# A change to a kernel

A Trainium2 kernel in raw Bass. Each change is traced through the code before it is run; then its result is given, and at the end why.

## The inputs

From the reference program:

~~~python
D_MODEL = 1024
BATCH = 1
SEQ = 256
DEPTH = 1
DEC_BATCH = 8
DEC_SEQ = 8
PAST_LEN = 2048
PAGE_SIZE = 128
DN_HEADS = 8
DN_DK = 128
DN_DV = 128
DN_CONV = 4
DN_CHUNK = 64
GM_WIDTH = 1024
GM_GROUPS = 8
GM_CHUNK = 128
N_EXPERTS = 32
TOP_K = 4
D_EXPERT = 1024
SWIGLU_LIMIT = 7.0
SWIGLU_ALPHA = 1.702
MOE_BLOCK = 128
PLE_DIM = 256
EPS = 1e-6
QK_W = DN_HEADS * DN_DK
V_W = DN_HEADS * DN_DV
QKV_W = 2 * QK_W + V_W
IN_SIZES = (QKV_W, DN_HEADS, DN_HEADS, V_W, GM_WIDTH, GM_WIDTH, D_MODEL, D_MODEL)
IN_COLS = sum(IN_SIZES)
kernel_name = 'hybrid_gdn_chunkmlp_moe_step'
~~~

The reference program's inputs, by name, type and shape:

~~~text
x_prompt: float32 [1, 256, 1024]
x_sample: float32 [8, 8, 1024]
state_delta: float32 [1, 8, 8, 128, 128]
state_conv: float32 [1, 8, 3, 3072]
p_prompt: float32 [1, 1, 256, 256]
p_sample: float32 [1, 8, 8, 256]
norm1_g: float32 [1, 1024]
w_in: float32 [1, 1024, 8208]
conv_w: float32 [1, 4, 3072]
a_log: float32 [1, 8]
dt_bias: float32 [1, 8]
dn_norm_g: float32 [1, 128]
w_proj_a: float32 [1, 1024, 1024]
gm_ln_g: float32 [1, 1024]
gm_ln_b: float32 [1, 1024]
gm_ws: float32 [1, 8, 128, 128]
gm_bs: float32 [1, 8, 128]
w_proj_b: float32 [1, 1024, 1024]
w_out: float32 [1, 1024, 1024]
norm2_g: float32 [1, 1024]
router_w: float32 [1, 1024, 32]
router_b: float32 [1, 32]
moe_w1: float32 [1, 32, 1024, 2048]
moe_b1: float32 [1, 32, 2048]
moe_w2: float32 [1, 32, 1024, 1024]
moe_b2: float32 [1, 32, 1024]
norm3_g: float32 [1, 1024]
ple_w: float32 [1, 256, 1024]
ple_gate_w: float32 [1, 1024, 1024]
final_norm_g: float32 [1024]
~~~

## The kernel

This version passes the check below. Parts that the changes do not touch are left out, as marked.

~~~python
from contextlib import ExitStack
import numpy as np
import concourse.bass as bass
from concourse import mybir
F32 = mybir.dt.float32
BF16 = mybir.dt.bfloat16
I32 = mybir.dt.int32
U32 = mybir.dt.uint32
ALU = mybir.AluOpType
ACT = mybir.ActivationFunctionType
AX = mybir.AxisListType
P = 128
D = 1024
KD = D // P
SEQ, DB, DS = 256, 8, 8
TOK = SEQ + DB * DS
TILES = ((0, 128), (128, 128), (256, 64))
# ... lines 18 to 22 left out
NE, TOPK = 32, 4
SLOTS = 64
MAXB = NE + TOK * TOPK // SLOTS
PLE = 256
EPS = 1e-6
LIMIT, ALPHA = 7.0, 1.702
# ... lines 29 to 60 left out
def hybrid_layer(nc, t):
    ctx = ExitStack()
    with ctx:
        sems = {}
        def sem(name):
            if name not in sems:
                sems[name] = ctx.enter_context(nc.semaphore(name))
            return sems[name]
        arena_words = 53000
        arena = ctx.enter_context(nc.sbuf_tensor("arena", [P, arena_words], F32))
# ... lines 71 to 89 left out
        x_at = region(3 * D)
# ... lines 91 to 97 left out
        def cst(name, rows=P, cols=None):
            at, n = CONST[name]
            return arena[0:rows, cst_at + at:cst_at + at + (n if cols is None else cols)]
        ident = cst("ident")
        slots = [view(a, KD, 512) for a in slot_at]
# ... lines 103 to 135 left out
        GR, S, S0x = [heads(big_at + i * 1024) for i in range(3)]
# ... lines 137 to 183 left out
        def moe(*dims):
            n = int(np.prod(dims))
            if mo[0] < big_at and mo[0] + n > v_at:
                mo[0] = big_at
            v = view(mo[0], *dims) if len(dims) > 1 else arena[:, mo[0]:mo[0] + n]
            mo[0] += n
            assert mo[0] <= small_at
            return v
        h2T = moe(KD, TOK)
        h2 = moe(3, D)
        rw = moe(KD, NE)
        rbias = moe(NE)
        b12 = moe(D + 2 * D)
        b12c = arena[:, v_at:v_at + 3 * D // 2].bitcast(BF16)
        b12s = arena[:, v_at + 3 * D // 2:v_at + 3 * D].bitcast(BF16)
# ... lines 199 to 204 left out
        mask = moe(3, NE)
        gmat = moe(3, NE)
        pos = moe(3, NE)
        etmp = moe(3, NE)
        chosen = moe(3 * TOPK * NE)
        chosen_g = moe(3 * TOPK * NE)
        logitT = moe(TOK)
        posT = moe(TOK)
        gmT = moe(TOK)
        cnt = moe(16)
        Eb = moe(SLOTS)
        Eb3 = moe(SLOTS // 2).bitcast(BF16)
        Eb3f = moe(SLOTS)
        posb = moe(3, SLOTS)
# ... lines 219 to 227 stand in the diff
        g_sb, u_sb, s_sb, a_sb = moe(512), moe(512), moe(512), moe(512)
        actT = moe(4, P)
        y_sb = moe(512)
        fng = view(slot_at[uslot3], D)
# ... lines 232 to 243 stand in the diff
            return ps[:, b:b + 2, :].rearrange("p a (h c) -> p (a h) c", c=P)[:, :, 0:n]
        G01, G23, G45 = (lambda n=P: pair(2, n)), (lambda n=P: pair(4, n)), (lambda n=P: pair(6, n))
        def blocks64(bank):
            return ps[:, bank, :].rearrange("p (h c) -> p h c", c=HB)
# ... lines 248 to 278 left out
        before = [len([c for c in range(NCH) if c % FRONT_SLOTS == s]) for s in range(6)]
        uslot = [(u + 2) % 6 for u in range(6)]
        class Chain:
# ... lines 282 to 286 left out
            def wait(self):
                self.eng.wait_ge(self.s, self.n)
            def link(self, ins):
                self(ins)
                self.wait()
        block = ctx.enter_context(nc.Block())
        @block.sync
        def _(sp):
            sp.dma_start(x[:, 0:2, :], t["x_prompt"][0].rearrange("(a p) d -> p a d", p=P)).then_inc(sem("x_in"), 16)
            sp.dma_start(x[0:64, 2, :], t["x_sample"].rearrange("b s d -> (b s) d")).then_inc(sem("x_in"), 16)
            sp.dma_start(arena[:, cst_at:cst_at + NCONST], t["consts"]).then_inc(sem("consts_in"), 16)
# ... lines 298 to 303 left out
            for c in range(FRONT_SLOTS):
                sp.dma_start(slots[c], chunk_src[c]).then_inc(landed[c], 16)
# ... lines 306 to 309 left out
            def chunk(c):
                sp.wait_ge(proj_done, free_at[c - FRONT_SLOTS])
                sp.dma_start(slots[c % FRONT_SLOTS], chunk_src[c]).then_inc(landed[c % FRONT_SLOTS], 16)
# ... lines 313 to 316 left out
            for h in range(H):
# ... lines 318 to 328 left out
                sp.dma_start(lng, t["gm_ln_g"].broadcast_to([P, D])).then_inc(sem("mlp_in"), 16)
                sp.dma_start(lnb, t["gm_ln_b"].broadcast_to([P, D])).then_inc(sem("mlp_in"), 16)
# ... lines 331 to 336 left out
            sp.dma_start(b12[0:NE, 0:2 * D], t["moe_b1"][0]).then_inc(sem("router_in"), 16)
            sp.dma_start(b12[0:NE, 2 * D:3 * D], t["moe_b2"][0]).then_inc(sem("router_in"), 16)
# ... lines 339 to 359 left out
            sp.wait_ge(sem("tables_ready"), 1)
# ... lines 361 to 370 left out
            nb = sp.value_load(tab[0:1, 96 + NE - 1:96 + NE], min_val=1, max_val=MAXB)
            for c in range(2):
                sp.wait_ge(used[uslot[c]], nb)
                sp.dma_start(slots[uslot[c]], wg[:, :, c * 512:(c + 1) * 512]).then_inc(landed[uslot[c]], 16)
            sp.wait_ge(used[uslot[2]], nb)
            sp.dma_start(slots[uslot[2]].rearrange("p k n -> p (k n)")[:, 0:2048].rearrange("p (k n) -> p k n", k=2),
                         t["ple_w"][0].rearrange("(k p) n -> p k n", p=P)).then_inc(landed[uslot[2]], 16)
            sp.wait_ge(used[uslot[3]], nb)
            sp.dma_start(ptok[:, 0:2, :], t["p_prompt"][0, 0].rearrange("(a p) d -> p a d", p=P)).then_inc(sem("ple_in"), 16)
            sp.dma_start(ptok[0:64, 2, :], t["p_sample"][0].rearrange("b s d -> (b s) d")).then_inc(sem("ple_in"), 16)
            sp.dma_start(fng, t["final_norm_g"].rearrange("(a d) -> a d", a=1).broadcast_to([P, D])).then_inc(sem("ple_in"), 16)
# ... lines 382 to 388 left out
        def _(pool):
# ... lines 390 to 466 left out
            part0, part1 = b12s[0:NE, :], b12c[0:NE, :]
            link = lambda ins, n: (ins.then_inc(sem("bias_chain"), 1), pool.wait_ge(sem("bias_chain"), n))
            link(pool.tensor_copy(part0, b12[0:NE, :]), 1)
            link(pool.tensor_tensor(b12[0:NE, :], b12[0:NE, :], part0, ALU.subtract), 2)
            link(pool.tensor_copy(part1, b12[0:NE, :]), 3)
            pool.dma_start(b12s[32:64, :], part1).then_inc(sem("bias_moved"), 16)
            link(pool.tensor_tensor(b12[0:NE, :], b12[0:NE, :], part1, ALU.subtract), 4)
# ... lines 474 to 479 stand in the diff
                return pe.matmul(out, lhsT, rhs, start=first, stop=last, skip_group_check=True)
            pe.wait_ge(sem("consts_in"), 16)
            pe.wait_ge(sem("rows_loaded"), 16 * 6)
            pe.transpose(pj[1][:, 0:121], rows_in[0:121, :], ident[0:121, 0:121]).then_inc(sem("rows_turned"), 1)
            for g in range(6):
                for i in range(4):
                    f = 4 * g + i
                    m = pe.transpose(ps[:, 2 + g, 24 * i:24 * i + 24], sc_rows[0:24, f * P:(f + 1) * P], ident[0:24, 0:24])
# ... lines 488 to 504 left out
            def rows(n, c, tt, lhs, ks=range(KD)):
# ... lines 506 to 520 left out
            for n in range(FT):
                features(n, n // 4, n % 4, hT)
                m = n - 3
                if 0 <= m < 2 * H:
# ... lines 525 to 529 left out
                    mm(ps[:, 2 + m % 6, 0:TOK], cst("ones"), sq[m % 2], True, True).then_inc(sem("sumsq_done"), 1)
# ... lines 531 to 543 left out
            def fill(halves=2):
                for _ in range(halves):
                    n, part = divmod(filled[0], 2)
# ... lines 547 to 719 left out
            for i in range(8):
                features(N_YB + i, C_PB + i // 4, i % 4, uT)
            pe.wait_ge(sem("merged"), KD)
# ... lines 723 to 736 stand in the diff
                for tt, (t0, tn) in enumerate(TILES[:2]):
                    m = pe.transpose(h2T_bank(k)[:, t0:t0 + tn], h2[0:tn, tt, k * P:(k + 1) * P], ident)
                m.then_inc(sem("hT_done"), 1)
# ... lines 740 to 743 left out
            for k in range(KD):
                m = pe.transpose(ps[:, 6, 64 * k:64 * k + 64], h2[0:64, 2, k * P:(k + 1) * P], ident[0:64, 0:64])
# ... lines 746 to 748 left out
                m = mm(ps[0:NE, 7, SEQ:TOK], rw[:, k, :], h2T[:, k, SEQ:TOK], k == 0, k == KD - 1)
            m.then_inc(sem("logits_done"), 1)
            pe.wait_ge(sem("logitT_ready"), 1)
# ... lines 752 to 762 stand in the diff
            pe.wait_ge(sem("blocks_ready"), 1)
            mm(ps[0:NE, 4, 8:9], cst("tri", NE, NE), cnt[0:NE, 4:5], True, True).then_inc(sem("through_done"), 1)
# ... lines 765 to 773 stand in the diff
                mm(ps[0:tn, 7, SLOTS * tt:SLOTS * tt + SLOTS], posT[0:NE, t0:t0 + tn], Eb[0:NE, :], True, True)
# ... lines 775 to 829 stand in the diff
                for u in range(4, 6):
                    s = uslot[u]
                    w = slots[s].rearrange("p k n -> p (k n)").rearrange("p (k n) -> p k n", k=4)
                    pe.wait_ge(landed[s], e * 16 + 16 * (before[s] + 1))
# ... lines 834 to 867 stand in the diff
                tt = min(n // 2, 2)
                t0, tn = TILES[tt]
                for k in range(kn):
                    if tt < 2:
                        m = mm(ps[:, bank, :], lhsT[:, k, t0:t0 + tn], weights(k, n % 2), k == 0, k == kn - 1)
                    else:
                        for g in range(2):
                            m = mm(ps[64 * g:64 * g + 64, bank, :], lhsT[:, k, t0:t0 + tn], weights(k, g), k == 0, k == kn - 1)
                return m
            def turn_h3(ks):
                pe.wait_ge(sem("xn_ready"), 9)
                for k in ks:
                    if k >= 3:
                        odd = (k - 3) % 2
                        pe.wait_ge(sem(("hT_ready", "hT_odd_ready")[odd]), KD + odd + (k - 3) // 2 + 1)
                    for tt, (t0, tn) in enumerate(TILES):
# ... lines 884 to 893 stand in the diff
            pe.wait_ge(sem("hT_ready"), KD + KD // 2)
            pe.wait_ge(sem("hT_odd_ready"), KD + 1 + KD // 2)
            for half in range(2):
                pe.wait_ge(landed[uslot[half]], 16 * (before[uslot[half]] + NE + 1))
# ... lines 898 to 904 stand in the diff
            ACTF = nc.scalar.activation
            def rms(tt, squares):
                tn = TILES[tt][1]
                ch.link(ACTF(squares[0:tn], x[0:tn, tt, :], ACT.Square, accum_out=ssq[0:tn, tt:tt + 1]))
                ACTF(rstd[0:tn, tt:tt + 1], ssq[0:tn, tt:tt + 1], ACT.Sqrt, bias=eps_col[0:tn], scale=1.0 / D).then_inc(sem("rms_ready"), 1)
# ... lines 910 to 915 left out
            for k in range(0, KD, 2):
                act.wait_ge(sem("hT_done"), k + 1)
                ACTF(hT[:, k, :], pj[k % 2][:, 0:TOK], ACT.Copy, scale=g1[:, k:k + 1]).then_inc(sem("hT_ready"), 1)
            def silu_part(n):
# ... lines 920 to 922 left out
                ACTF(sg[n % 2][:, 0:CW], cv[n % 2][:, 0:CW], ACT.Sigmoid).then_inc(sem("sig_done"), 1)
            act.wait_ge(sem("pool_zeroed"), 3)
            for n in range(FT):
# ... lines 926 to 931 left out
                ACTF(zpad[n % 3][:, 3:3 + SEQ], pj[n % 2][:, 0:SEQ], ACT.Copy).then_inc(bank_free[n % 2], 1)
# ... lines 933 to 935 left out
                if 0 <= m < 2 * H:
                    act.wait_ge(sem("sumsq_done"), m + 1)
                    ACTF(rs[:, m, :], ps[:, 2 + m % 6, 0:TOK], ACT.Copy).then_inc(sem("ln_done"), 1)
# ... lines 939 to 948 left out
            def keep(halves=2):
                for _ in range(halves):
                    n, part = divmod(left[0], 2)
# ... lines 952 to 955 left out
                    if N_V <= n < N_MA:
# ... lines 957 to 961 left out
                        else:
                            for g in range(2):
                                c0 = 512 * half + 256 * g
                                m = ACTF(vtok[0:64, 2, c0:c0 + 256], pj[n % 2][64 * g:64 * g + 64, 0:256], ACT.Copy)
                        m.then_inc(bank_free[n % 2], 1)
                    else:
                        dst = gateT if n < N_U else uT if n < N_V else maT if n < N_MB else mbT
                        i = (n - N_GATE) % 8 if n < N_V else (n - N_MA) % 8
                        ACTF(dst[:, i, :], pj[n % 2][:, 0:TOK], ACT.Copy).then_inc(bank_free[n % 2], 1)
            ch(ACTF(rs, rs, ACT.Ln, bias=cst("eps")))
            keep()
            ch.wait()
            ACTF(rs[:, 0:H], rs[:, 0:H], ACT.Exp, bias=cst("qscale"), scale=-0.5).then_inc(sem("rs_ready"), 1)
# ... lines 975 to 982 left out
            for tt, (t0, tn) in enumerate(TILES):
# ... lines 984 to 999 left out
                for lev in range(LEVELS[tt]):
                    i = L0 + lev
                    if lev == 6:
# ... lines 1003 to 1006 left out
                        ACTF(Wd[64:128], blocks64(6)[64:128], ACT.Copy).then_inc(sem("W_ready"), 1)
                    elif lev:
                        act.wait_ge(sem("W_done"), i + 1)
                        ACTF(Wd[0:tn], blocks64(6)[0:tn], ACT.Copy).then_inc(sem("W_ready"), 1)
# ... lines 1011 to 1014 left out
                if tt < 2:
                    act.wait_ge(sem("r_done"), tt + 1)
                    ACTF(r[0:tn], G45()[0:tn], ACT.Copy).then_inc(sem("r_ready"), 1)
# ... lines 1018 to 1026 left out
                ACTF(W[0:tn], G01()[0:tn], ACT.Copy).then_inc(sem("u_ready"), 1)
                keep(4)
                act.wait_ge(sem("sumsq_done"), 2 * H + tt + 1)
                ACTF(rT[:, :, 0:tn], G01(tn), ACT.Ln, bias=cst("eps"), scale=1.0 / P).then_inc(sem("ln_done"), 1)
# ... lines 1031 to 1043 left out
            ACTF(sgm, gateT, ACT.Sigmoid).then_inc(sem("branch_sig_ready"), 1)
            spread_u(3)
            keep()
            ACTF(maT, maT, ACT.Sigmoid).then_inc(sem("branch_sig_ready"), 1)
# ... lines 1048 to 1053 left out
            ACTF(mbT, mbT, ACT.Sigmoid).then_inc(sem("branch_sig_ready"), 1)
# ... lines 1055 to 1057 left out
            ACTF(mrs, mvar, ACT.Sqrt, bias=cst("eps"), scale=1.0 / D).then_inc(sem("ln_std_ready"), 1)
            def turned(ks):
                for k in ks:
                    act.wait_ge(sem("hT_done"), KD + k // 2 * 2 + 2)
                    ACTF(h2T[:, k, 0:SEQ], h2T_bank(k), ACT.Copy, scale=g2[:, k:k + 1]).then_inc(sem("hT_ready"), 1)
            for tt in range(3):
                if tt == 2:
                    turned((0, 1))
                evacuated(act, N_WO + 3 + tt)
                rms(tt, h2[:, tt, :])
            turned((4, 5))
            act.wait_ge(sem("top_ready"), 1)
# ... lines 1070 to 1077 stand in the diff
                act.wait_ge(sem("glu_gate_ready"), b + 1)
# ... lines 1079 to 1094 stand in the diff
                ACTF(h3T[:, k, :], ps[:, H3_BANKS[k % 3], 0:TOK], ACT.Copy, scale=g3[:, k:k + 1]).then_inc(sem("hT_ready"), 1)
            for n in range(5):
# ... lines 1097 to 1103 stand in the diff
                    rms(tt, h2[:, tt, :])
        @block.vector
        def _(dve):
            ch = Chain(dve, sem("dve_chain"))
            TT, TS, STT = dve.tensor_tensor, dve.tensor_scalar, dve.scalar_tensor_tensor
            def over_heads(ap, rows, n):
                return ap.rearrange("p (a c) -> p a c", a=1).broadcast_to([rows, H, n])
# ... lines 1111 to 1114 left out
            def normalise(k, tt, dst):
# ... lines 1116 to 1118 left out
                TS(dst[0:tn, tt, :], x[0:tn, tt, :], rstd[0:tn, tt:tt + 1], None, ALU.mult).then_inc(sem("xn_ready"), 1)
# ... lines 1120 to 1125 left out
            for k in range(1, KD, 2):
                dve.wait_ge(sem("hT_done"), k + 1)
                TS(hT[:, k, :], pj[k % 2][:, 0:TOK], g1[:, k:k + 1], None, ALU.mult).then_inc(sem("hT_odd_ready"), 1)
# ... lines 1129 to 1139 left out
            for n in range(FT):
# ... lines 1141 to 1148 left out
                STT(a, z[:, TAPS - 1:TAPS - 1 + CW], g_conv[:, TAPS - 1, n:n + 1], a, ALU.mult, ALU.add).then_inc(sem("conv_done"), 1)
# ... lines 1150 to 1158 left out
            ch.wait()
# ... lines 1160 to 1182 left out
            TT(dcol, gce[:, :, 8:16], gce[:, :, 0:8], ALU.subtract).then_inc(sem("gce_ready"), 1)
            for tt, (t0, tn) in enumerate(TILES):
# ... lines 1185 to 1216 left out
                for lev in range(LEVELS[tt]):
                    i = L0 + lev
                    last = lev == LEVELS[tt] - 1
                    if lev == 0:
                        dve.wait_ge(sem("Al_ready"), masks_before(tt) + 1)
                        dve.wait_ge(sem("W_done"), i + 1)
                        TT(XTd[0:tn], over_heads(cst("ident64", tn), tn, HB), Al[0][0:tn], ALU.subtract).then_inc(sem("XT_ready"), 1)
                        TT(Xd[0:tn], over_heads(cst("ident64", tn), tn, HB), blocks64(6)[0:tn], ALU.subtract).then_inc(sem("X_ready"), 1)
                    elif lev == 6:
                        dve.wait_ge(sem("DT_done"), i - tt)
                        TS(XT[0:64, :, HB:], blocks64(4)[0:64], -1.0, None, ALU.mult).then_inc(sem("XT_ready"), 1)
                    else:
                        if not last:
                            dve.wait_ge(sem("D_done"), i - 2 * tt)
                            dve.wait_ge(sem("X_ready"), i - tt)
                            TT(Xd[0:tn], Xd[0:tn], blocks64(2)[0:tn], ALU.subtract).then_inc(sem("X_ready"), 1)
                        dve.wait_ge(sem("DT_done"), i - tt)
                        dve.wait_ge(sem("XT_ready"), i)
                        TT(XTd[0:tn], XTd[0:tn], blocks64(4)[0:tn], ALU.subtract).then_inc(sem("XT_ready"), 1)
# ... lines 1236 to 1238 left out
                elif tt == 1:
                    dve.wait_ge(sem("kS_done"), 1)
                    ch.link(TT(rT[:, :, 0:tn], G01(tn), GR[:, :, 0:tn], ALU.mult))
                    TT(rT[:, :, 0:tn], vT, rT[:, :, 0:tn], ALU.subtract).then_inc(sem("rT_ready"), 1)
                    dve.tensor_copy(qS[:, :, 0:tn], G23(tn)).then_inc(sem("qS_ready"), 1)
                else:
                    dve.wait_ge(sem("r_done"), 3)
                    for h in range(H):
# ... lines 1247 to 1252 left out
                        STT(r[0:64, h, :], r[0:64, h, :], kdec[0:64, h:h + 1], G45()[0:64, h, :], ALU.mult, ALU.add).then_inc(sem("r_ready"), 1)
# ... lines 1254 to 1263 left out
                dve.nop().then_inc(sem("o_ready"), 1)
# ... lines 1265 to 1281 left out
            for h in range(H):
# ... lines 1283 to 1286 left out
                bank = [6, 4][h % 2]
                TT(S0[h % 4].rearrange("p b v -> p (b v)"), S0[h % 4].rearrange("p b v -> p (b v)"),
                   ps[:, bank:bank + 2, :].rearrange("p a c -> p (a c)"), ALU.add).then_inc(sem("S0_new"), 1)
# ... lines 1290 to 1300 left out
            for tt, (t0, tn) in enumerate(TILES):
                TS(vtok[0:tn, tt, :], vtok[0:tn, tt, :], msum[0:tn, tt:tt + 1], None, ALU.subtract).then_inc(sem("vc_ready"), 1)
            def norm_v(tt):
# ... lines 1304 to 1310 left out
                TT(vtok[0:tn, tt, :], vtok[0:tn, tt, :], lnb[0:tn], ALU.add).then_inc(sem("vnorm_ready"), 1)
# ... lines 1312 to 1318 left out
            TT(WT, G01(), over_heads(cst("tri"), P, P), ALU.mult).then_inc(sem("WT_ready"), 1)
            TT(WT8[0:64], G23(64)[0:64], over_heads(cst("tri8", 64, 64), 64, 64), ALU.mult).then_inc(sem("WT_ready"), 1)
# ... lines 1321 to 1341 left out
            for i in range(8):
# ... lines 1343 to 1351 left out
                TT(mixT[:, i, :], mixT[:, i, :], tmp, ALU.add).then_inc(sem("merged"), 1)
# ... lines 1353 to 1355 left out
            for half in range(2):
                for tt, (t0, tn) in enumerate(TILES):
                    n = N_WO + 3 * half + tt
                    dve.wait_ge(proj_done, n + 1)
                    if tt < 2:
                        xa = x[:, tt, 512 * half:512 * half + 512]
                        TT(xa, xa, pj[n % 2], ALU.add).then_inc(bank_free[n % 2], 1)
                    else:
# ... lines 1364 to 1366 left out
                        TT(xa, xa, pj[n % 2][0:64, 0:256], ALU.add).then_inc(bank_free[n % 2], 1)
                    if half and tt < 2:
                        normalise(2, tt, h2)
            def turned(ks):
                for k in ks:
                    dve.wait_ge(sem("hT_done"), KD + k // 2 * 2 + 2)
                    TS(h2T[:, k, 0:SEQ], h2T_bank(k), g2[:, k:k + 1], None, ALU.mult).then_inc(sem("hT_odd_ready"), 1)
            turned((2, 3, 6))
            normalise(2, 2, h2)
            turned((7,))
# ... lines 1377 to 1386 stand in the diff
            dve.wait_ge(sem("router_in"), 16 * 4)
            ex = cst("expert")
            dve.wait_ge(sem("logits_done"), 1)
            dve.tensor_copy(logitT[0:NE], ps[0:NE, 7, 0:TOK]).then_inc(sem("logitT_ready"), 1)
            dve.wait_ge(sem("logits_done"), 2)
            ch.wait()
            ch(TT(logit[0:64, 2, :], ps[0:64, 6, 2 * NE:3 * NE], rbias[0:64], ALU.add))
# ... lines 1394 to 1397 left out
            ch.wait()
            TT(gates[:, :, 0:TOPK], top8[:, :, 0:TOPK], top8[:, :, 0:1].broadcast_to([P, 3, TOPK]), ALU.subtract).then_inc(sem("top_ready"), 1)
            for tt in range(3):
                ch(dve.max_index(idx8[:, tt, :].bitcast(U32), top8[:, tt, :], logit[:, tt, :]))
            ch.wait()
# ... lines 1403 to 1407 left out
            dve.tensor_reduce(mask, choices(chosen).rearrange("p t k e -> p t e k"), AX.X, ALU.add).then_inc(sem("mask_ready"), 1)
# ... lines 1409 to 1414 left out
            ch.link(dve.tensor_reduce(gmat, choices(chosen_g).rearrange("p t k e -> p t e k"), AX.X, ALU.add))
# ... lines 1416 to 1419 left out
            ch.link(TS(cnt[q, 0:4], cst("thr", NE), cnt[q, 8:9], None, ALU.is_lt))
            ch.link(dve.tensor_reduce(cnt[q, 9:10], cnt[q, 0:4], AX.X, ALU.add))
            TS(cnt[q, 4:5], cnt[q, 9:10], 1.0, None, ALU.add).then_inc(sem("blocks_ready"), 1)
# ... lines 1423 to 1431 stand in the diff
            ch.link(TT(cnt[q, 6:7], cnt[q, 5:6], cnt[q, 4:5], ALU.subtract))
            ch.link(TS(cnt[q, 7:8], cnt[q, 6:7], float(SLOTS), None, ALU.mult))
            ch.link(TS(Eb3f[q], cst("block", NE), cnt[q, 5:6], None, ALU.is_lt))
            ch.link(STT(Eb[q], cst("block", NE), cnt[q, 6:7], Eb3f[q], ALU.is_ge, ALU.mult))
            for i in range(3):
                m = dve.tensor_copy(Eb3[32 * i:32 * i + 32, :], Eb[q])
                ch(m)
            ch.wait()
# ... lines 1440 to 1446 stand in the diff
                ch(STT(posb[R, tt, :], cst("block", tn), -float(SLOTS), ps[R, 7, SLOTS * tt:SLOTS * tt + SLOTS], ALU.mult, ALU.add))
                ch(dve.tensor_copy(gateb[R, tt, :], ps[R, 7, 256 + SLOTS * tt:256 + SLOTS * tt + SLOTS]))
# ... lines 1449 to 1462 stand in the diff
                for tt, (t0, tn) in enumerate(TILES):
# ... lines 1464 to 1488 stand in the diff
                dve.wait_ge(sem("hT_done"), 2 * KD + 1 + k + 1)
                TS(h3T[:, k, :], ps[:, H3_BANKS[k % 3], 0:TOK], g3[:, k:k + 1], None, ALU.mult).then_inc(sem("hT_odd_ready"), 1)
            for n in range(5):
                tt = min(n // 2, 2)
                tn = TILES[tt][1]
                dve.wait_ge(sem("ple_sig_ready"), n + 1)
                dve.wait_ge(sem("ple_done"), n + 1)
                s_ = [g_sb, u_sb][n % 2]
                ch.link(TT(s_, s_, ps[:, PLE_BANKS[n], :], ALU.mult))
                if tt < 2:
                    xa = x[:, tt, 512 * (n % 2):512 * (n % 2) + 512]
                    TT(xa, xa, s_, ALU.add).then_inc(sem("ple_added"), 1)
                else:
# ... lines 1502 to 1504 left out
                    TT(xb, xb, ple_moved, ALU.add).then_inc(sem("ple_added"), 1)
# ... lines 1506 to 1531 left out
~~~

## The check

Each version is built for the chip and then run in the instruction-level simulator with its race detector on. The run must end, and the outputs must be finite and agree with the reference within bounds. A version can fail by a data race, a semaphore race, a deadlock, NaN or inf, wrong values, a read of memory that it has not written, or a refusal by the build. The simulator fills memory that was never written with NaN and refuses most reads of bytes that still belong to an earlier tile.

## Change 1, to the kernel above

~~~diff
--- before.py
+++ after.py
@@ -219,9 +219,10 @@
         gateb = moe(3, SLOTS)
         tabf = moe(160)
         tab = moe(160).bitcast(I32)
-        Psel = moe(3, SLOTS)
+        Psel1 = moe(3, SLOTS)
+        Psel = moe(3, SLOTS // 2).bitcast(BF16)
         Pg = moe(3, P)
-        PgT = moe(3 * P)
+        PgT = moe(TOK)
         xsel = moe(512)
         xselT = moe(KD, SLOTS)
         Ebc = moe(SLOTS // 2).bitcast(BF16)
@@ -232,12 +233,20 @@
         ptok = view(slot_at[uslot3] + D, 3, PLE)
         pT = moe(2, TOK)
         h3T = h2T
-        LAST_BANKS = (6, 0, 2)
-        P_BANKS = (5, 3)
-        PLE_BANKS = (4, 5, 6, 7, 2)
-        H3_BANKS = (0, 1, 3)
+        GATE_B, TURN_B, UP_B = 5, 6, 7
+        P_BANKS = (5, 6)
+        PLE_BANKS = (5, 6, 7, 0, 1)
+        H3_BANKS = (2, 3, 4)
+        GATE_BANKS = (2, 3)
+        part_words = D // 2
+        h2_parts = arena[:, x_at:x_at + 6 * part_words].bitcast(BF16).rearrange("p (t i d) -> p t i d", t=2, i=3)
+        sample_parts = [b12[:, i * part_words:(i + 1) * part_words].bitcast(BF16) for i in range(3)]
         ple_moved = y_sb[0:64]
         assert mo[0] <= small_at, (mo[0], small_at)
+        def part_of(tt, i):
+            if tt < 2:
+                return h2_parts[:, tt, i, :]
+            return sample_parts[(0, 2, 1)[i]][0:64, :]
         ps = ctx.enter_context(nc.psum_tensor("ps", [P, 8, 512], F32))
         pj = [ps[:, 0, :], ps[:, 1, :]]
         def pair(b, n=P):
@@ -474,6 +483,11 @@
             pool.wait_ge(sem("bias_moved"), 16)
             link(pool.tensor_copy(part1, b12[0:NE, :]), 5)
             pool.dma_start(b12s[64:96, :], part1).then_inc(sem("bias_moved"), 16)
+            pool.wait_ge(sem("sel_done"), 1)
+            for i in range(2):
+                for tt, (t0, tn) in enumerate(TILES):
+                    pool.wait_ge(sem("part_ready"), 3 * i + tt + 1)
+                    pool.tensor_tensor(h2[0:tn, tt, :], h2[0:tn, tt, :], part_of(tt, i)[0:tn], ALU.subtract).then_inc(sem("bias_chain"), 1)
         @block.tensor
         def _(pe):
             def mm(out, lhsT, rhs, first, last):
@@ -723,14 +737,20 @@
             for half in range(2):
                 for tt in range(3):
                     rows(N_WO + 3 * half + tt, C_WO + half, tt, mixT)
-            def select(value, tiles=(0, 1, 2)):
-                pe.wait_ge(sem("psel_ready"), value)
-                for tt in tiles:
-                    tn = TILES[tt][1]
+            def select_first():
+                pe.wait_ge(sem("psel_ready"), 1)
+                for tt, (t0, tn) in enumerate(TILES):
                     for g in range(2):
-                        m = mm(ps[64 * g:64 * g + 64, 3, :], Psel[0:tn, tt, :], h2[0:tn, tt, 512 * g:512 * g + 512], tt == 0, tt == 2)
-                if tt == 2:
-                    m.then_inc(sem("sel_done"), 1)
+                        m = mm(ps[64 * g:64 * g + 64, TURN_B, :], Psel1[0:tn, tt, :], h2[0:tn, tt, 512 * g:512 * g + 512], tt == 0, tt == 2)
+                m.then_inc(sem("sel_done"), 1)
+            def select(value):
+                pe.wait_ge(sem("psel_ready"), value * 2 - 1)
+                rows = [(Psel[:, tt, :], h2_parts[:, tt, i, :]) for tt in range(2) for i in range(3)]
+                rows += [(Psel[:, 2, :], sample_parts[0]), (Psel[0:64, 2, :], sample_parts[1][0:64, :])]
+                for i, (pick, part) in enumerate(rows):
+                    for g in range(2):
+                        m = mm(ps[64 * g:64 * g + 64, TURN_B, :], pick, part[:, 512 * g:512 * g + 512], i == 0, i == len(rows) - 1)
+                m.then_inc(sem("sel_done"), 1)
             pe.wait_ge(sem("xn_ready"), 5)
             pe.wait_ge(sem("router_in"), 16 * 4)
             for k in range(KD):
@@ -752,11 +772,14 @@
             for tt, (t0, tn) in enumerate(TILES):
                 m = pe.transpose(ps[0:tn, 6, NE * tt:NE * tt + NE], logitT[0:NE, t0:t0 + tn], ident[0:NE, 0:NE])
             m.then_inc(sem("logits_done"), 1)
+            for tt in range(2):
+                for g in range(2):
+                    mm(ps[:, 2 * tt + g, :], ident, x[:, tt, 512 * g:512 * g + 512], True, True)
             pe.wait_ge(sem("mask_ready"), 1)
             for tt, (t0, tn) in enumerate(TILES):
                 for s in range(tt + 1):
                     lhs = cst("before", tn, tn) if s == tt else cst("ones", P, tn)
-                    m = mm(ps[0:tn, 3, NE * tt:NE * tt + NE], lhs, mask[0:TILES[s][1], s, :], s == 0, s == tt)
+                    m = mm(ps[0:tn, 5, NE * tt:NE * tt + NE], lhs, mask[0:TILES[s][1], s, :], s == 0, s == tt)
             for tt, (t0, tn) in enumerate(TILES):
                 m = mm(ps[0:NE, 4, 0:1], mask[0:tn, tt, :], cst("ones", tn, 1), tt == 0, tt == 2)
             m.then_inc(sem("rank_done"), 1)
@@ -765,9 +788,9 @@
             pe.wait_ge(sem("rank_ready"), 3)
             for tt, (t0, tn) in enumerate(TILES):
                 pe.transpose(ps[0:NE, 5, t0:t0 + tn], pos[0:tn, tt, :], ident[0:tn, 0:tn])
-                m = pe.transpose(ps[0:NE, 6, t0:t0 + tn], gmat[0:tn, tt, :], ident[0:tn, 0:tn])
+                m = pe.transpose(ps[0:NE, 7, t0:t0 + tn], gmat[0:tn, tt, :], ident[0:tn, 0:tn])
             m.then_inc(sem("rankT_done"), 1)
-            select(1, (0,))
+            select_first()
             pe.wait_ge(sem("E_ready"), 1)
             pe.wait_ge(sem("rankT_ready"), 2)
             for tt, (t0, tn) in enumerate(TILES):
@@ -775,55 +798,57 @@
                 mm(ps[0:tn, 7, 256 + SLOTS * tt:256 + SLOTS * tt + SLOTS], gmT[0:NE, t0:t0 + tn], Eb[0:NE, :], True, True)
             mm(ps[0:1, 4, 128:192], cst("eid", NE), Eb[0:NE, :], True, True)
             mm(ps[0:1, 4, 192:224], cnt[0:NE, 5:6], ident[0:NE, 0:NE], True, True).then_inc(sem("perblock_done"), 1)
-            select(1, (1, 2))
             def turn_rows(value):
                 pe.wait_ge(sem("xsel_ready"), value)
                 for j in range(4):
-                    m = pe.transpose(ps[:, 5, P * j:P * j + P], xsel[:, P * j:P * j + P], ident)
+                    m = pe.transpose(ps[:, TURN_B, P * j:P * j + P], xsel[:, P * j:P * j + P], ident)
                 m.then_inc(sem("xT_done"), 1)
-            def combine(tt, y_value, free_value):
-                t0, tn = TILES[tt]
-                if tt == 0:
-                    pe.wait_ge(sem("ysb_ready"), y_value)
-                    pe.wait_ge(sem("pgT_ready"), y_value)
-                pe.wait_ge(sem("comb_free"), free_value)
+            def combine(ready):
+                pe.wait_ge(sem("ysb_ready"), ready)
+                pe.wait_ge(sem("pgT_ready"), ready)
+                for tt in range(2):
+                    for g in range(2):
+                        mm(ps[:, 2 * tt + g, :], PgT[64 * g:64 * g + 64, P * tt:P * tt + P], y_sb[64 * g:64 * g + 64, :], False, True)
                 for g in range(2):
-                    m = mm(ps[:, 6 + g, :], PgT[64 * g:64 * g + 64, t0:t0 + P], y_sb[64 * g:64 * g + 64, :], True, True)
+                    m = mm(ps[64 * g:64 * g + 64, 4, :], PgT[64 * g:64 * g + 64, 2 * P:TOK], y_sb[64 * g:64 * g + 64, :], False, True)
                 m.then_inc(sem("comb_done"), 1)
             turn_rows(1)
             pe.wait_ge(sem("tables_ready"), 1)
+            for g in range(2):
+                mm(ps[64 * g:64 * g + 64, 4, :], ident[0:64, 0:64], x[0:64, 2, 512 * g:512 * g + 512], True, True)
             nb = pe.value_load(tab[0:1, 96 + NE - 1:96 + NE], min_val=1, max_val=MAXB)
             pe.nop().then_inc(sem("pgT_done"), 1)
             pe.wait_ge(sem("bias_moved"), 32)
             pe.wait_ge(sem("bias_chain"), 5)
+            block_expert = pe.alloc_register("block_expert")
+            pe.reg_mov(block_expert, 0)
             with pe.Fori(0, nb) as b:
-                e = pe.value_load(tab[0:1, bass.ds(b, 1)], min_val=0, max_val=NE - 1)
-                hid_free = sem("hid_free")
-                pe.wait_ge(hid_free, b + 1)
+                e = pe.snap(block_expert, min_val=0, max_val=NE - 1)
                 pe.wait_ge(sem("xselT_ready"), b + 1)
                 for u in range(4):
                     s = uslot[u]
                     w = slots[s].rearrange("p k n -> p (k n)").rearrange("p (k n) -> p k n", k=2)
                     pe.wait_ge(landed[s], e * 16 + 16 * (before[s] + 1))
-                    for kk in range(2):
-                        k = 2 * u + kk
-                        for part in range(2):
+                    for part, bank in enumerate((GATE_B, UP_B)):
+                        if u == 0 and part == 1:
+                            pe.wait_ge(sem("ysb_ready"), b + 1)
+                        for kk in range(2):
+                            k = 2 * u + kk
                             for g in range(2):
                                 c0 = 1024 * part + 512 * g
-                                m = mm(ps[64 * g:64 * g + 64, part, :], xselT[:, k, :], w[:, kk, c0:c0 + 512], k == 0, False)
+                                m = mm(ps[64 * g:64 * g + 64, bank, :], xselT[:, k, :], w[:, kk, c0:c0 + 512], k == 0, False)
                     m.then_inc(used[s], 1)
-                    if u < 3:
-                        combine(u, b + 1, b * 3 + u + 1)
                 pe.wait_ge(sem("ebc_ready"), b + 1)
-                for part in range(2):
+                for part, bank in enumerate((GATE_B, UP_B)):
                     for g in range(2):
                         c0 = 1024 * part + 512 * g
-                        m = mm(ps[64 * g:64 * g + 64, part, :], Ebc[0:96, :], b12s[0:96, c0:c0 + 512], False, True)
+                        m = mm(ps[64 * g:64 * g + 64, bank, :], Ebc[0:96, :], b12s[0:96, c0:c0 + 512], False, True)
                 m.then_inc(sem("hid_done"), 1)
+                combine(b + 1)
                 select(b + 2)
                 pe.wait_ge(sem("act_ready"), b + 1)
                 for j in range(4):
-                    m = pe.transpose(ps[:, 4, P * j:P * j + P], a_sb[:, P * j:P * j + P], ident)
+                    m = pe.transpose(ps[:, GATE_B, P * j:P * j + P], a_sb[:, P * j:P * j + P], ident)
                 m.then_inc(sem("actT_done"), 1)
                 turn_rows(b + 2)
                 pe.wait_ge(sem("actT_ready"), b + 1)
@@ -834,34 +859,25 @@
                     for kk in range(4):
                         k = 4 * (u - 4) + kk
                         for g in range(2):
-                            m = mm(ps[64 * g:64 * g + 64, 2, :], actT[:, k % 4, 64 * (k // 4):64 * (k // 4) + 64],
+                            m = mm(ps[64 * g:64 * g + 64, UP_B, :], actT[:, k % 4, 64 * (k // 4):64 * (k // 4) + 64],
                                    w[:, kk, 512 * g:512 * g + 512], k == 0, False)
                     m.then_inc(used[s], 1)
+                pe.reg_mov(block_expert, pe.value_load(tab[0:1, bass.ds(b + 1, 1)], min_val=0, max_val=NE - 1))
                 for g in range(2):
                     c0 = 2048 + 512 * g
-                    m = mm(ps[64 * g:64 * g + 64, 2, :], Ebc[0:96, :], b12s[0:96, c0:c0 + 512], False, True)
+                    m = mm(ps[64 * g:64 * g + 64, UP_B, :], Ebc[0:96, :], b12s[0:96, c0:c0 + 512], False, True)
                 m.then_inc(sem("y_done"), 1)
+                pe.wait_ge(sem("xselT_ready"), b + 2)
                 pe.wait_ge(sem("pg_ready"), b + 1)
                 for tt, (t0, tn) in enumerate(TILES):
-                    m = pe.transpose(ps[:, 4, t0:t0 + tn], Pg[0:tn, tt, :], ident[0:tn, 0:tn])
+                    m = pe.transpose(ps[:, TURN_B, t0:t0 + tn], Pg[0:tn, tt, :], ident[0:tn, 0:tn])
                 m.then_inc(sem("pgT_done"), 1)
+            combine(nb + 1)
             pe.wait_ge(sem("ple_in"), 48)
-            pe.wait_ge(sem("xselT_ready"), nb + 1)
-            pe.wait_ge(sem("xsel_ready"), nb + 1)
             for k in range(2):
                 for tt, (t0, tn) in enumerate(TILES):
                     m = pe.transpose(ps[:, P_BANKS[k], t0:t0 + tn], ptok[0:tn, tt, k * P:(k + 1) * P], ident[0:tn, 0:tn])
             m.then_inc(sem("pT_done"), 1)
-            pe.wait_ge(sem("ysb_ready"), nb + 1)
-            pe.wait_ge(sem("pgT_ready"), nb + 1)
-            for tt, (t0, tn) in enumerate(TILES):
-                if tt < 2:
-                    pe.wait_ge(sem(("comb_free", "hid_free")[tt]), (nb * 3 + 1, nb + 1)[tt])
-                else:
-                    pe.wait_ge(sem("pT_ready"), 2)
-                for g in range(2):
-                    m = mm(ps[:, LAST_BANKS[tt] + g, :], PgT[64 * g:64 * g + 64, t0:t0 + P], y_sb[64 * g:64 * g + 64, :], True, True)
-                m.then_inc(sem("comb_done"), 1)
             pe.wait_ge(landed[uslot[2]], 16 * (before[uslot[2]] + NE + 1))
             wp = slots[uslot[2]].rearrange("p k n -> p (k n)")[:, 0:2048].rearrange("p (k n) -> p k n", k=2)
             def ple_products(n, bank, lhsT, weights, kn):
@@ -884,10 +900,11 @@
                         m = pe.transpose(ps[:, H3_BANKS[k % 3], t0:t0 + tn], h2[0:tn, tt, k * P:(k + 1) * P], ident[0:tn, 0:tn])
                     m.then_inc(sem("hT_done"), 1)
             for n in range(5):
-                if n == 2:
-                    pe.wait_ge(sem("comb_free"), nb * 3 + 2)
+                if n == 0:
+                    pe.wait_ge(sem("pT_ready"), 2)
+                elif n == 3:
+                    pe.wait_ge(sem("x_summed"), 1)
                 elif n == 4:
-                    pe.wait_ge(sem("comb_free"), nb * 3 + 4)
                     turn_h3(range(3))
                 ple_products(n, PLE_BANKS[n], pT, lambda k, g: wp[:, k, 512 * g:512 * g + 512], 2).then_inc(sem("ple_done"), 1)
             turn_h3(range(3, KD))
@@ -898,7 +915,7 @@
             for n in range(5):
                 if n >= 2:
                     pe.wait_ge(sem("ple_sig_ready"), n - 1)
-                ple_products(n, n % 2, h3T, lambda k, g: slots[uslot[g]][:, k, :], KD).then_inc(sem("ple_done"), 1)
+                ple_products(n, GATE_BANKS[n % 2], h3T, lambda k, g: slots[uslot[g]][:, k, :], KD).then_inc(sem("ple_done"), 1)
         @block.scalar
         def _(act):
             ch = Chain(act, sem("act_chain"))
@@ -1070,8 +1087,16 @@
             ACTF(gates[:, :, 0:TOPK], gates[:, :, 0:TOPK], ACT.Exp).then_inc(sem("gexp_ready"), 1)
             def rows_out(value):
                 act.wait_ge(sem("sel_done"), value)
-                ACTF(xsel, ps[:, 3, :], ACT.Copy).then_inc(sem("xsel_ready"), 1)
+                ACTF(xsel, ps[:, TURN_B, :], ACT.Copy).then_inc(sem("xsel_ready"), 1)
             rows_out(1)
+            act.wait_ge(sem("bias_chain"), 5)
+            act.wait_ge(sem("pgT_done"), 1)
+            for tt, (t0, tn) in enumerate(TILES):
+                ACTF(part_of(tt, 0), h2[0:tn, tt, :], ACT.Copy).then_inc(sem("part_ready"), 1)
+            for i in range(2):
+                for tt, (t0, tn) in enumerate(TILES):
+                    act.wait_ge(sem("bias_chain"), 5 + 3 * i + tt + 1)
+                    ACTF(part_of(tt, i + 1), h2[0:tn, tt, :], ACT.Copy).then_inc(sem("part_ready"), 1)
             act.wait_ge(sem("tables_ready"), 1)
             nb = act.value_load(tab[0:1, 96 + NE - 1:96 + NE], min_val=1, max_val=MAXB)
             with act.Fori(0, nb) as b:
@@ -1079,16 +1104,16 @@
                 ACTF(s_sb, g_sb, ACT.Sigmoid, scale=ALPHA).then_inc(sem("glu_sig_ready"), 1)
                 rows_out(b + 2)
                 act.wait_ge(sem("actT_done"), b + 1)
-                ACTF(actT.rearrange("p j c -> p (j c)"), ps[:, 4, :], ACT.Copy).then_inc(sem("actT_ready"), 1)
+                ACTF(actT.rearrange("p j c -> p (j c)"), ps[:, GATE_B, :], ACT.Copy).then_inc(sem("actT_ready"), 1)
                 act.wait_ge(sem("y_done"), b + 1)
-                ACTF(y_sb, ps[:, 2, :], ACT.Copy).then_inc(sem("ysb_ready"), 1)
+                ACTF(y_sb, ps[:, UP_B, :], ACT.Copy).then_inc(sem("ysb_ready"), 1)
                 act.wait_ge(sem("pgT_done"), b + 2)
-                ACTF(PgT[:, 0:TOK], ps[:, 4, 0:TOK], ACT.Copy).then_inc(sem("pgT_ready"), 1)
+                ACTF(PgT, ps[:, TURN_B, 0:TOK], ACT.Copy).then_inc(sem("pgT_ready"), 1)
             act.wait_ge(sem("pT_done"), 1)
             for k in range(2):
                 ACTF(pT[:, k, :], ps[:, P_BANKS[k], 0:TOK], ACT.Copy).then_inc(sem("pT_ready"), 1)
             for tt in range(3):
-                act.wait_ge(sem("comb_free"), nb * 3 + 2 + tt)
+                act.wait_ge(sem("x_summed"), tt + 1)
                 rms(tt, h2[:, tt, :])
             for k in range(0, KD, 2):
                 act.wait_ge(sem("hT_done"), 2 * KD + 1 + k + 1)
@@ -1097,7 +1122,7 @@
                 act.wait_ge(sem("ple_done"), 5 + n + 1)
                 if n >= 2:
                     act.wait_ge(sem("ple_added"), n - 1)
-                ACTF([g_sb, u_sb][n % 2], ps[:, n % 2, :], ACT.Sigmoid).then_inc(sem("ple_sig_ready"), 1)
+                ACTF([g_sb, u_sb][n % 2], ps[:, GATE_BANKS[n % 2], :], ACT.Sigmoid).then_inc(sem("ple_sig_ready"), 1)
                 if n % 2 or n == 4:
                     tt = n // 2
                     act.wait_ge(sem("ple_added"), n + 1)
@@ -1377,10 +1402,13 @@
             dve.wait_ge(sem("hT_done"), 2 * KD + 1)
             TT(h2T[:, :, SEQ:TOK], ps[:, 6, :].rearrange("p (k s) -> p k s", k=KD),
                g2.rearrange("p (k a) -> p k a", a=1).broadcast_to([P, KD, DB * DS]), ALU.mult).then_inc(sem("hT_odd_ready"), 1)
-            def pick(column):
-                for tt, (t0, tn) in enumerate(TILES):
+            def pick(column, value):
+                for tt, (t0, tn) in reversed(list(enumerate(TILES))):
                     m = TS(Psel[0:tn, tt, :], cst("slot", tn, SLOTS), column(tt, tn), None, ALU.is_equal)
-                m.then_inc(sem("psel_ready"), 1)
+                    if tt == 2:
+                        m.then_inc(sem("psel_ready"), 1)
+                dve.wait_ge(sem("psel_ready"), value)
+                dve.tensor_copy(Psel[64:128, 2, :], Psel[0:64, 2, :]).then_inc(sem("psel_ready"), 1)
             ch(dve.memset(logit[:, 2, :], 0.0))
             dve.memset(y_sb, 0.0).then_inc(sem("ysb_ready"), 1)
             dve.memset(PgT, 0.0).then_inc(sem("pgT_ready"), 1)
@@ -1423,9 +1451,11 @@
             for tt, (t0, tn) in enumerate(TILES):
                 R = slice(0, tn)
                 ch.link(TS(etmp[R, tt, :], mask[R, tt, :], -FAR, FAR, ALU.mult, ALU.add))
-                TT(pos[R, tt, :], etmp[R, tt, :], ps[R, 3, NE * tt:NE * tt + NE], ALU.add).then_inc(sem("rank_ready"), 1)
+                TT(pos[R, tt, :], etmp[R, tt, :], ps[R, 5, NE * tt:NE * tt + NE], ALU.add).then_inc(sem("rank_ready"), 1)
             dve.wait_ge(sem("rank_ready"), 3)
-            pick(lambda tt, tn: pos[0:tn, tt, 0:1])
+            for tt, (t0, tn) in enumerate(TILES):
+                m = TS(Psel1[0:tn, tt, :], cst("slot", tn, SLOTS), pos[0:tn, tt, 0:1], None, ALU.is_equal)
+            m.then_inc(sem("psel_ready"), 1)
             dve.wait_ge(sem("through_done"), 1)
             dve.wait_ge(sem("blocks_ready"), 1)
             ch.link(dve.tensor_copy(cnt[q, 5:6], ps[q, 4, 8:9]))
@@ -1440,7 +1470,7 @@
             dve.nop().then_inc(sem("E_ready"), 1)
             dve.wait_ge(sem("rankT_done"), 1)
             TS(posT[q], ps[q, 5, 0:TOK], cnt[q, 7:8], None, ALU.add).then_inc(sem("rankT_ready"), 1)
-            dve.tensor_copy(gmT[q], ps[q, 6, 0:TOK]).then_inc(sem("rankT_ready"), 1)
+            dve.tensor_copy(gmT[q], ps[q, 7, 0:TOK]).then_inc(sem("rankT_ready"), 1)
             dve.wait_ge(sem("perblock_done"), 1)
             for tt, (t0, tn) in enumerate(TILES):
                 R = slice(0, tn)
@@ -1449,14 +1479,15 @@
             ch(dve.tensor_copy(tab[0:1, 0:64], ps[0:1, 4, 128:192]))
             ch.link(dve.tensor_copy(tab[0:1, 96:128], ps[0:1, 4, 192:224]))
             dve.nop().then_inc(sem("tables_ready"), 1)
-            dve.nop().then_inc(sem("hid_free"), 1)
-            dve.nop().then_inc(sem("comb_free"), 1)
             nb = dve.value_load(tab[0:1, 96 + NE - 1:96 + NE], min_val=1, max_val=MAXB)
             def rows_turned(value):
                 dve.wait_ge(sem("xT_done"), value)
-                TT(xselT.rearrange("p (g j) s -> p g j s", g=2), ps[:, 5, :].rearrange("p (j g s) -> p g j s", j=4, g=2),
+                TT(xselT.rearrange("p (g j) s -> p g j s", g=2), ps[:, TURN_B, :].rearrange("p (j g s) -> p g j s", j=4, g=2),
                    g2.rearrange("p (g j a) -> p g j a", g=2, a=1).broadcast_to([P, 2, 4, SLOTS]), ALU.mult).then_inc(sem("xselT_ready"), 1)
             rows_turned(1)
+            dve.wait_ge(sem("part_ready"), 6)
+            ch.link(dve.tensor_copy(sample_parts[0][64:128, :], sample_parts[2][0:64, :]))
+            dve.wait_ge(sem("part_ready"), 9)
             with dve.Fori(0, nb) as b:
                 dve.wait_ge(sem("pgT_done"), b + 1)
                 dve.tensor_copy(Ebc[0:96, :], Eb3[0:96, bass.ds(b, 1)].broadcast_to([96, SLOTS])).then_inc(sem("ebc_ready"), 1)
@@ -1464,25 +1495,22 @@
                     m = TS(Pg[0:tn, tt, :], cst("slot", tn), posb[0:tn, tt, bass.ds(b, 1)], gateb[0:tn, tt, bass.ds(b, 1)], ALU.is_equal, ALU.mult)
                 m.then_inc(sem("pg_ready"), 1)
                 dve.wait_ge(sem("sel_done"), b + 1)
-                pick(lambda tt, tn: posb[0:tn, tt, bass.ds(b + 1, 1)])
-                for tt, (t0, tn) in enumerate(TILES):
-                    dve.wait_ge(sem("comb_done"), b * 3 + tt + 1)
-                    dve.wait_ge(sem("comb_free"), b * 3 + 1)
-                    TT(x[0:tn, tt, :], x[0:tn, tt, :], ps[0:tn, 6:8, :].rearrange("p a c -> p (a c)"), ALU.add).then_inc(sem("comb_free"), 1)
+                pick(lambda tt, tn: posb[0:tn, tt, bass.ds(b + 1, 1)], b * 2 + 2)
                 dve.wait_ge(sem("hid_done"), b + 1)
-                TS(g_sb, ps[:, 0, :], LIMIT, None, ALU.min).then_inc(sem("glu_gate_ready"), 1)
-                TS(u_sb, ps[:, 1, :], LIMIT, -LIMIT, ALU.min, ALU.max).then_inc(sem("hid_free"), 1)
-                dve.wait_ge(sem("hid_free"), b + 2)
+                TS(g_sb, ps[:, GATE_B, :], LIMIT, None, ALU.min).then_inc(sem("glu_gate_ready"), 1)
+                TS(u_sb, ps[:, UP_B, :], LIMIT, -LIMIT, ALU.min, ALU.max).then_inc(sem("glu_up_ready"), 1)
+                dve.wait_ge(sem("glu_up_ready"), b * 2 + 1)
                 STT(u_sb, u_sb, 1.0, g_sb, ALU.add, ALU.mult).then_inc(sem("glu_up_ready"), 1)
-                dve.wait_ge(sem("glu_up_ready"), b + 1)
+                dve.wait_ge(sem("glu_up_ready"), b * 2 + 2)
                 dve.wait_ge(sem("glu_sig_ready"), b + 1)
                 TT(a_sb, u_sb, s_sb, ALU.mult).then_inc(sem("act_ready"), 1)
                 rows_turned(b + 2)
-            for tt, (t0, tn) in enumerate(TILES):
-                dve.wait_ge(sem("comb_done"), nb * 3 + tt + 1)
-                dve.wait_ge(sem("comb_free"), nb * 3 + 1)
-                b0 = LAST_BANKS[tt]
-                TT(x[0:tn, tt, :], x[0:tn, tt, :], ps[0:tn, b0:b0 + 2, :].rearrange("p a c -> p (a c)"), ALU.add).then_inc(sem("comb_free"), 1)
+            dve.wait_ge(sem("comb_done"), nb + 1)
+            for tt in range(2):
+                dve.tensor_copy(x[:, tt, :], ps[:, 2 * tt:2 * tt + 2, :].rearrange("p a c -> p (a c)")).then_inc(sem("x_summed"), 1)
+            ch(dve.tensor_copy(x[0:64, 2, 0:512], ps[0:64, 4, :]))
+            dve.tensor_copy(x[0:64, 2, 512:1024], ps[64:128, 4, :]).then_inc(sem("x_summed"), 1)
+            ch.wait()
             for tt in range(3):
                 normalise(3, tt, h2)
             for k in range(1, KD, 2):
~~~

### Trace

1. The hunks in order.
- `Psel1` fp32 is new, `Psel` becomes bf16, `PgT` shrinks to 320 words.
- New banks: `GATE_B, TURN_B, UP_B = 5, 6, 7`; banks 0 to 4 hold the running sum of `x`. `h2_parts` overlays `x` (3072 words at `x_at` hold 6 x 512 words: 3072 words, the whole region). `sample_parts` overlay `b12` words 0 to 1535.
- Pool: six subtracts on `h2`, `bias_chain` 6 to 11.
- PE: `select_first`, a bf16 `select`, seeding of banks 0 to 4, rank to bank 5, `gmat` transpose to bank 7, accumulating `combine`, `block_expert`, tail banks.
- ACT: nine part copies (`part_ready`), new banks, `x_summed`.
- DVE: `pick` with two increments, `glu_up_ready` twice a trip, `hid_free` and `comb_free` removed, final copies.

2. Extent of `h2_parts`. `6 * part_words` = 6 x 512 = 3072 words = `3 * D`. `x` is [P, 3, D]. Tile `t` of the parts is 3 x 512 = 1536 words. So `h2_parts[:, 0]` covers words 0 to 1535, `h2_parts[:, 1]` words 1536 to 3071. Per part: (0,0) 0-511, (0,1) 512-1023, (0,2) 1024-1535, (1,0) 1536-2047, (1,1) 2048-2559, (1,2) 2560-3071. `x` tile 2 is words 2048 to 3071, hit only by parts (1,1) and (1,2).

3. Is `x` read into PSUM before it is overwritten? Tiles 0 and 1 are seeded before `mask_ready`, ahead of `select_first`; matmuls complete in program order by the Trainium skill, "PSUM — Partial Sum Buffer", so `sel_done` 1, awaited in `rows_out(1)`, covers them. Tile 2 is seeded later: `mm(ps[64 * g:64 * g + 64, 4, :], ident[0:64, 0:64], x[0:64, 2, ...])`, followed by `value_load` and `pe.nop().then_inc(sem("pgT_done"), 1)`. ACT's `act.wait_ge(sem("pgT_done"), 1)` is the only line that ties the writes of parts (1,1) and (1,2) to this read.

4. Does that nop signal completion? The same page states that an increment on a trailing nop fires once earlier instructions are dispatched, not completed. In the passing code this nop was only a counter seed with no PE access to guard. The printed `dve.nop()` increments follow a `ch.wait()`, a `ch.link` or a `dve.wait_ge`, which has already waited for completion; here no wait stands between the two matmuls and the nop. Is there another path? ACT writes part (1,1) after `bias_chain` 5+0+1+1 = 7, which comes from Pool's subtract, after `sel_done` 1 and `part_ready` 2. `sel_done` 1 precedes the seed matmuls in PE order, and `part_ready` comes from ACT itself. The next PE increment on a matmul is `used[s]` or `hid_done` in trip 0, and neither ACT nor Pool waits on them before the copies. The PE read of `x[0:64, 2, 0:512]` (words 2048-2559) and ACT's write of `h2_parts[:, 1, 1, :]` are unordered in completion. The same holds for columns 512 to 1023 and part (1,2).

5. Bank 4 reads before the seed: `tab` copies end in `ch.link`, then `tables_ready`, which PE awaits just before the seed. The `cnt[q, 5:6]` read is linked earlier. Closed.

6. Accumulation bits. Banks 0 to 3 get `True, True` over all 128 partitions and 512 columns, bank 4 in two halves on different quadrants. Inside the loop only `combine` writes banks 0 to 4, with `first` False, so it adds. Trip 0 adds the memset `PgT` and `y_sb`, zero. `ps[:, 2*tt+g]` goes to separate banks for each row half, and bank 4's two writes go to partitions 0-63 and 64-127. Whether banks 2 and 3 are free at seeding depends on `h2T_bank`, which is left out.

7. Bank 5 and 7 before the loop. The rank reads end at `rank_ready` 3, awaited before the `pos` transposes. `gmT` is read from bank 7 and `rankT_ready` 2 precedes the per-block matmuls. The `logitT` read of bank 7 is closed by `logitT_ready`. `select_first` into bank 6 follows `psel_ready` 1, which comes after the linked logit work. Trip 0's gate matmul follows `xselT_ready` 1, later than the `posT` read on DVE; bank 7 follows `tables_ready`.

8. `psel_ready` counts. It is 1 after `Psel1`. Trip 0: the tile 2 compare gives 2, the wait is 0*2+2 = 2, the copy gives 3, and `select(2)` waits 3. Trip 3: 8, 9, `select(5)` waits 9. The tile 1 and 0 compares lie before the copy in DVE's FIFO. The next `pick` waits `sel_done` b+1, given by the previous `select`. `glu_up_ready`: 1 and 2 on trip 0, 2b+1 and 2b+2 after; matches.

9. Bank 6 in trip b: `select(b+2)`, ACT copy, `xsel_ready` b+2, `turn_rows`, DVE read, `xselT_ready` b+2, `Pg` transposes, ACT copy, `pgT_ready` b+2, which `combine` of trip b+1 awaits before the next `select`. Bank 5: `act_ready` b+1 follows the `g_sb` read; `actT_ready` b+1 precedes the next gate matmul. Bank 7: the down projection follows `act_ready`; the next up matmul waits `ysb_ready` b+1 with the index of that trip. At trip 1 that is 2: memset 1 plus trip 0's copy. Correct. `y_sb` is rewritten after `y_done`, which follows `combine` on PE.

10. Parts. Pool waits `part_ready` 3i+tt+1 and increments `bias_chain` to 5+3i+tt+1, which ACT awaits: i=1, tt=2 gives 6 and 11. `part_of(2, 1)` is `sample_parts[2]`, increment number 6, matching the DVE wait; it is copied under part 0 at partitions 64-127, and `Psel[64:128, 2]` duplicates the picks. Part 2 is `sample_parts[1][0:64]`. All three terms are summed. `b12` reads end at `bias_chain` 5, awaited by ACT; `part_ready` 9 precedes the DVE loop. Whether `b12` overlaps `b12c` rests on the left-out layout; `b12c` sits at `v_at` and `moe` skips that range.

11. `block_expert` starts at 0; each expert has at least one block (`+ 1.0`), so block 0 is expert 0. The last trip loads `tab[nb]`, at most index 52, inside the 64 written words.

12. Tail. `combine(nb+1)` precedes the `pT` transposes, so banks 5 and 6 are free. `pT_ready` 2 guards PLE banks 5 and 6; banks 0 and 1 follow `x_summed` 1; banks 2 to 4 follow `xn_ready` 9, after the final copies. Gate banks 2 and 3 follow the `hT_ready` waits.

13. Weighing. Counts and values close. An open place is step 4: the overwrite of `x` tile 2 rests on a nop increment behind two matmuls, with no completion edge. That missing order is present on every schedule, although timing may hide it in the values. The Trainium skill does not say how the detector credits a nop, which leaves room for a pass. The forecast is a data race on words 2048 to 3071 of the `x` region.

Verdict before the run: it fails with a data race (chance of passing: 36 in 100).

### Result

The version failed with a data race.

~~~text
RaceCondition: Single-core race (core 0)
WRITE(arena) without proper synchronization with prior op READ(arena) which is PE instruction #1781, but this WRITE is only synchronized with PE instructions through #1776.
Prior Instruction I-2830 :  PE Matmult wait:S[tables_ready]>=1 out=[dt.float32@ps_set+2048:[[4096, 64], [1, 512]]] in=[dt.float32@arena_set+28075:[[53000, 64], [1, 512]], dt.float32@arena_set+24576:[[53000, 64], [1, 64]]] start_tensor_calc=True stop_tensor_calc=True tile_size=(64, 64) tile_position=(0, 0) 
Current Instruction I-3618 : ACT Activation wait:S[bias_chain]>=7 out=[dt.bfloat16@arena_set+56150:[[106000, 128], [1, 1024]]] in=[dt.float32@arena_set+32683:[[53000, 128], [1, 1024]], 0, 1, 0] func=ActivationFunctionType.Copy  update:S[part_ready]++1
~~~

## Trying a fix

Step 4 found this fault: the ACT part copy after bias_chain 7 overwrites words from 28075, which PE #1781, the bank 4 seed, reads; ACT holds PE only through #1776. A repair can put pgT_done 1 on the last seed matmul, where ACT already waits, instead of the nop.

~~~diff
--- before.py
+++ after.py
@@ -816,7 +816,7 @@
             pe.wait_ge(sem("tables_ready"), 1)
             for g in range(2):
-                mm(ps[64 * g:64 * g + 64, 4, :], ident[0:64, 0:64], x[0:64, 2, 512 * g:512 * g + 512], True, True)
+                m = mm(ps[64 * g:64 * g + 64, 4, :], ident[0:64, 0:64], x[0:64, 2, 512 * g:512 * g + 512], True, True)
+            m.then_inc(sem("pgT_done"), 1)
             nb = pe.value_load(tab[0:1, 96 + NE - 1:96 + NE], min_val=1, max_val=MAXB)
-            pe.nop().then_inc(sem("pgT_done"), 1)
             pe.wait_ge(sem("bias_moved"), 32)
             pe.wait_ge(sem("bias_chain"), 5)
~~~

The increment now fires when the second seed matmul completes, and matmuls complete in order, so both reads of x tile 2 precede parts (1,1) and (1,2). The count stays 1 before the loop, as ACT and DVE expect, and the PE waits before it do not depend on the part copies, so no cycle forms. A second fault in the loop or tail, or a bank reader in left-out lines, remains the main risk. Chance of passing: 85 in 100.

The patched version passed the check.

The run confirms that the increment on the last seed matmul orders both reads of `x` tile 2 before parts (1,1) and (1,2), and that no further fault shows in the simulator; the patched version was not run on a chip. The patch cures the fault. It keeps the whole change, and `pgT_done` keeps its count.

## Why change 1 failed

The rule comes from the Trainium skill, "PSUM — Partial Sum Buffer": an increment on a trailing nop fires once earlier instructions are dispatched, while an increment on the matmul fires at completion.

Before the change no `h2_parts` overlaid `x`, and the nop only seeded the count.

By that page the order is missing on a chip too, and a late read would corrupt the seed of the sample rows; the ACT and Pool work in between likely hides it often (not run).

The trace in hindsight. Step 4 decided it, using the offsets of step 2.

The message settles the doubt of step 13: the detector did not credit the nop with the seed matmul. The second pair, columns 512 to 1023 against part (1,2), is not reported; the repaired increment covers it.

Three places rested on left-out lines: step 4's remark on the `dve.nop()` increments (the lines before the `o_ready` nop are not printed), step 6 (`h2T_bank`) and step 10 (the `b12` layout). The patched version keeps those lines and passes, so the check found no fault there.

To carry over. When a change overlays a buffer and reuses an existing semaphore to guard the overwrite, check which instruction carries the increment: one on a `nop` does not signal that the matmuls before it have finished reading, unless a wait or an explicit drain ahead of the `nop` has already covered their completion.
